# A change to a kernel

A Trainium2 kernel in raw Bass. Each change is traced through the code before it is run; then its result is given, and at the end why.

## The inputs

From the reference program:

~~~python
D_MODEL = 1024
BATCH = 1
SEQ = 1024
DEPTH = 2
DEC_BATCH = 1
DEC_SEQ = 32
PAST_LEN = 512
CHUNK = 64
HEAD_DIM = 64
MIX_WIDTH = D_MODEL
A_WIDTH = MIX_WIDTH // 2
N_HEADS_A = A_WIDTH // HEAD_DIM
N_KV_A = 2
GROUP_A = N_HEADS_A // N_KV_A
KV_WIDTH_A = N_KV_A * HEAD_DIM
WINDOW = 128
WINDOW_CHUNKS = WINDOW // CHUNK
SWA_CACHE = min(WINDOW, PAST_LEN)
ROPE_THETA = 10000.0
R_WIDTH = MIX_WIDTH - A_WIDTH
N_HEADS_R = R_WIDTH // HEAD_DIM
DECAY_LORA = max(32, int(round(1.8 * D_MODEL ** 0.5 / 32)) * 32)
AAA_LORA = max(32, int(round(1.8 * D_MODEL ** 0.5 / 32)) * 32)
GATE_LORA = max(32, int(round(0.6 * D_MODEL ** 0.8 / 32)) * 32)
RWKV_PROJ = 3 * R_WIDTH + DECAY_LORA + AAA_LORA + GATE_LORA
GN_EPS = 6.4e-4
IN_COLS = A_WIDTH + 2 * KV_WIDTH_A + RWKV_PROJ
MEM_LEN = 256
MEM_HEADS = 4
MEM_HEAD_DIM = 128
MEM_WIDTH = MEM_HEADS * MEM_HEAD_DIM
D_FF = -(-8 * D_MODEL // (3 * 256)) * 256
RMS_EPS = 1e-6
NEG_INF = -1e30
N_NORMS = 7
~~~

The reference program's inputs, by name, type and shape:

~~~text
x_prompt: float32 [1, 1024, 1024]
mem_prompt: float32 [1, 256, 1024]
x_sample: float32 [1, 32, 1024]
cache_swa_k: float32 [2, 1, 128, 2, 64]
cache_swa_v: float32 [2, 1, 128, 2, 64]
cache_mem_k: float32 [2, 1, 256, 4, 128]
cache_mem_v: float32 [2, 1, 256, 4, 128]
state_rwkv: float32 [2, 1, 8, 64, 64]
state_shift: float32 [2, 1, 1, 1824]
norm_gains: float32 [2, 7, 1024]
w_in: float32 [2, 1024, 2592]
attn_sink: float32 [2, 8]
shift_mu: float32 [2, 1824]
rwkv_vecs: float32 [2, 6, 512]
rwkv_rk: float32 [2, 8, 64]
rwkv_w2: float32 [2, 64, 512]
rwkv_a2: float32 [2, 64, 512]
rwkv_g2: float32 [2, 160, 512]
w_out: float32 [2, 1024, 1024]
w_mem_q: float32 [2, 1024, 512]
w_mem_kv: float32 [2, 1024, 1024]
w_mem_o: float32 [2, 512, 1024]
w_gate_up: float32 [2, 1024, 5632]
w_down: float32 [2, 2816, 1024]
~~~

## The kernel

This version passes the check below. Parts that the changes do not touch are left out, as marked.

~~~python
from contextlib import ExitStack
import numpy as np
import concourse.bass as bass
from concourse import mybir
F32 = mybir.dt.float32
F32R = mybir.dt.float32r
ALU = mybir.AluOpType
ACT = mybir.ActivationFunctionType
AX = mybir.AxisListType
P = 128
D_MODEL, SEQ, DEC_SEQ, DEPTH, PAST_LEN = 1024, 1024, 32, 2, 512
T = SEQ + DEC_SEQ
CH = 3
CW = T // CH
DB = D_MODEL // P
HEAD, CHUNK, WINDOW = 64, 64, 128
# ... lines 17 to 33 left out
C_ID, C_PERM, C_ONE, C_BD, C_BDM, C_CEN = (i * P for i in range(6))
# ... lines 35 to 38 left out
C_AE = 16 * P
# ... lines 40 to 42 left out
def constants():
# ... lines 44 to 61 left out
    for it in range(4):
        at = C_AE + it * 256
# ... lines 64 to 79 left out
def build(nc, io, ctx):
    def sb(name, shape, dt=F32):
        return ctx.enter_context(nc.sbuf_tensor(name, shape, dt))
    R1 = sb("R1", [P, DB, T])
# ... lines 84 to 87 left out
    WRAW = sb("WRAW", [P, 2, 1024])
    WH, WL = sb("WH", [P, 2, 1024], F32R), sb("WL", [P, 2, 1024], F32R)
    CST = sb("CST", [P, C_COLS])
# ... lines 91 to 95 left out
    AUX = sb("AUX", [P, 1088])
    PS = ctx.enter_context(nc.psum_tensor("PS", [P, 8 * 512], F32))
# ... lines 98 to 102 left out
    def S(name):
        if name.endswith("_psum"):
            name = "product_for_vector" if name in for_vector else "product_for_scalar"
        if name not in sems:
            sems[name] = ctx.enter_context(nc.semaphore(name))
        return sems[name]
    def give(e, *names):
        for name in names:
            e.sem_inc(S(name), 1)
    def bank(b, a=0, z=512):
# ... lines 113 to 123 left out
    def cst(at, w=P):
# ... lines 125 to 133 left out
    SC = r2flat[:, 3 * T:3 * T + 2048].rearrange("p (h k) -> p h k", h=8)
# ... lines 135 to 146 left out
    LTM, XXF = r2flat[:, 3 * T:3 * T + 1536], r2flat[:, 3 * T + 1536:3 * T + 2560]
    T1F = r2flat[:, 3 * T + 2560:3 * T + 3072]
    ATM = AUX[:, 768:1024].rearrange("p (x t) -> p x t", x=2)
    QS = tflat[:, 2560:2816].rearrange("p (x t) -> p x t", x=2)
    w0 = 6 * T
    US = r2flat[:, w0:w0 + 256].rearrange("p (x t) -> p x t", x=2)
    MVS = r2flat[:, w0 + 256:w0 + 512].rearrange("p (x t) -> p x t", x=2)
    ELF = r2flat[:, w0 + 512:w0 + 1536]
# ... lines 155 to 159 left out
    def heads(buf, at, n, tiles):
        return buf[0:n, at:at + 2 * tiles * n].rearrange("p (g t) -> p g t", g=2 * tiles)
    SBD = AUX[:, 0:128]
# ... lines 163 to 168 stand in the diff
    CV = xq[:, 1024:2048].rearrange("p (k d) -> p k d", k=2)
    CKR = xq[:, 2048:3072].rearrange("p (k d) -> p k d", k=2)
# ... lines 171 to 178 left out
    def _(e):
        def weight(slot, src, view=None):
            e.wait_ge(S(f"w_free{slot}"), 1)
            e.sem_inc(S(f"w_free{slot}"), -1)
            dst = WRAW[:, slot, :]
            e.dma_start(view(dst) if view else dst, src).then_inc(S(f"w_full{slot}"), 16)
# ... lines 185 to 190 left out
        with e.Fori(0, DEPTH) as l:
            stream(io["w_mem_kv"], l, 4)
            stream(io["w_in"], l, 2)
            for s in range(2):
                e.wait_ge(S(f"w_free{s}"), 1)
                e.sem_inc(S(f"w_free{s}"), -1)
                for g in range(2):
                    done = "k_part" if g == 0 else f"w_full{s}"
                    e.dma_start(WRAW[:, s, :].rearrange("p (k g n) -> p k g n", k=DB, g=2)[:, :, g, :],
                                w_block(io["w_in"], l, A_WIDTH + s * HEAD, HEAD)).then_inc(S(done), 16)
# ... lines 201 to 237 left out
    def _(e):
# ... lines 239 to 242 left out
        def moved(n=1):
            e.reg_add(due, due, 16 * n)
            e.wait_ge(S("moves"), e.snap(due, min_val=16))
            give(e, "moves_seen")
# ... lines 247 to 266 left out
        with e.Fori(0, DEPTH) as l:
# ... lines 268 to 330 left out
            def level_masks(u):
                _, n, tiles, levels = unit(u)
                mask = lambda at: CST[0:n, at:at + n].unsqueeze(1).broadcast_to([n, 2 * tiles, n])
                lt, xt = heads(LTM, 0, n, tiles), heads(XXF, 512, n, tiles)
                e.wait_ge(S("lt_ready"), 1)
                e.sem_inc(S("lt_ready"), -1)
                for s in range(levels):
                    e.wait_ge(S("elt_free"), 1)
                    e.sem_inc(S("elt_free"), -1)
                    e.tensor_tensor(heads(ELF, (s % 2) * 512, n, tiles), lt, mask(C_LV + s * P), ALU.mult).then_inc(S("elt_ready"), 1)
                    if s == 0:
                        e.tensor_tensor(xt, lt, mask(C_NU), ALU.mult).then_inc(S("pool_done"), 1)
                        e.wait_ge(S("pool_done"), 1)
# ... lines 344 to 367 stand in the diff
                moved()
                give(e, "y_saved")
            e.wait_ge(S("shc_ready"), 1)
            e.sem_inc(S("shc_ready"), -1)
            for g, out in ((0, "new_state_shift_prompt"), (1, "new_state_shift_sample")):
                o = lay(out).rearrange("a b c n -> (a b c) n")
                at = g * 64
                move(o[:, 0:14 * P].rearrange("a (b p) -> (a b) p", p=P), AUX[at:at + 14, 256:384])
                move(o[:, 14 * P:RWKV_PROJ], AUX[at + 14:at + 15, 256:288])
            moved(4)
# ... lines 378 to 404 left out
    def _(e):
        def claim(*banks):
            for b in banks:
                e.wait_ge(S(f"bank{b}"), 1)
                e.sem_inc(S(f"bank{b}"), -1)
        def transposes(items, b, name, base=0):
            claim(b)
            for n, (src, off) in enumerate(items):
                k, m = src.shape
                ins = e.matmul(PS[0:m, b * 512 + off:b * 512 + off + k], src, CST[0:k, C_ID:C_ID + k],
                               is_transpose=True, start=True, stop=True)
            ins.then_inc(S(name), 1)
# ... lines 417 to 452 left out
        with e.Fori(0, DEPTH) as l:
# ... lines 454 to 478 left out
            def att(i, n, slot, parts):
                tok = bass.ds(i, n)
# ... lines 481 to 488 left out
                for hs, h in enumerate(HS):
# ... lines 490 to 492 left out
                    for ks, nk, col in parts:
                        at = 1024 + hs * 256 + col
# ... lines 495 to 534 left out
            def by_token(u):
                t0, n, tiles, _ = unit(u)
                for x in range(tiles):
                    transposes([(R1[:, a, t0 + x * n:t0 + (x + 1) * n], o * P) for o, a in enumerate((0, 2, 3, 4))], x, "tm_psum")
            def scores(u, x):
                t0, n, _, _ = unit(u)
# ... lines 541 to 558 stand in the diff
                e.wait_ge(S("tm_ready"), 1)
                e.sem_inc(S("tm_ready"), -1)
# ... lines 561 to 563 left out
                claim(yb)
                for x in range(tiles):
                    for h in range(2):
                        e.matmul(PS[h * HEAD:(h + 1) * HEAD, yb * 512 + x * n:yb * 512 + (x + 1) * n], bkv(u)[0:n, x, 2, h * HEAD:(h + 1) * HEAD],
                                 heads(LTM, 1024, n, tiles)[:, 2 * x + h, :], start=(x == 0), stop=False, skip_group_check=True)
                claim(3)
                for x in range(tiles):
                    for h in range(2):
                        at = 1536 + x * P + h * HEAD
                        ins = e.matmul(PS[0:n, at:at + HEAD], heads(LTM, 512, n, tiles)[:, 2 * x + h, :], bkv(u)[0:n, x, 2, h * HEAD:(h + 1) * HEAD],
                                       start=True, stop=True)
                ins.then_inc(S("mv_psum"), 1)
            def level_left(u, s):
                _, n, tiles, _ = unit(u)
                e.wait_ge(S("elt_ready"), 1)
# ... lines 579 to 602 stand in the diff
            def solved(u):
                _, n, tiles, _ = unit(u)
# ... lines 605 to 611 stand in the diff
                                       xt[:, 2 * x + h, :], start=True, stop=True)
                ins.then_inc(S("pts_psum"), 1)
                e.wait_ge(S("mv_ready"), 1)
                e.sem_inc(S("mv_ready"), -1)
                claim(3)
                for x in range(tiles):
                    for h in range(2):
                        at = 1536 + x * P + h * HEAD
                        ins = e.matmul(PS[0:n, at:at + HEAD], xt[:, 2 * x + h, :], MVS[0:n, x, h * HEAD:(h + 1) * HEAD], start=True, stop=True)
                ins.then_inc(S("q_psum"), 1)
            def chunk_u(u, c):
# ... lines 623 to 625 left out
                if c == 0:
                    e.wait_ge(S("pq_ready"), 1)
# ... lines 628 to 634 stand in the diff
            def chunk_state(u, c):
                _, n, _, _ = unit(u)
# ... lines 637 to 643 stand in the diff
                _, n, tiles, _ = unit(u)
                yb = (4, 7)[u % 2]
                for x in range(tiles):
                    for h in range(2):
                        ins = e.matmul(PS[h * HEAD:(h + 1) * HEAD, yb * 512 + x * n:yb * 512 + (x + 1) * n], US[0:n, x, h * HEAD:(h + 1) * HEAD],
                                       heads(tflat, 1536 + (u % 2) * 512, n, tiles)[:, 2 * x + h, :], start=False, stop=True, skip_group_check=True)
                ins.then_inc(S("y_psum"), 1)
            with e.Fori(0, PAIRS) as j:
# ... lines 652 to 663 left out
                for c in range(CH):
                    claim(3 + c)
# ... lines 666 to 669 left out
                for c in range(CH):
                    claim(c)
# ... lines 672 to 674 left out
                for c in range(CH):
                    claim(3 + c)
# ... lines 677 to 682 stand in the diff
                    if u > 0:
                        chunk_u(u - 1, 0)
# ... lines 685 to 693 stand in the diff
                        if u > 0 and s < 3:
# ... lines 695 to 701 left out
                def state_out():
                    e.wait_ge(S("state_ready"), 1)
                    e.sem_inc(S("state_ready"), -1)
                    transposes([(SBD, 0)], 0, "sio_psum")
# ... lines 706 to 716 stand in the diff
                    claim(c)
# ... lines 718 to 720 left out
                for c in range(CH):
                    claim(3 + c)
# ... lines 723 to 725 left out
            claim(0)
# ... lines 727 to 820 left out
    def _(e):
        def copy(dst, src):
            return e.copy(dst, src)
# ... lines 824 to 827 left out
        def evac(slot, dst, m=P, cw=CW, ch=CH, name="dense_psum", b0=None, then=True):
# ... lines 829 to 836 left out
                e.sem_inc(S("act_done"), -1)
# ... lines 838 to 840 left out
        def squares(src, n=T):
# ... lines 842 to 852 left out
                e.sem_inc(S("act_done"), -1)
# ... lines 854 to 869 left out
            e.sem_inc(S("act_done"), -1)
# ... lines 871 to 882 left out
        with e.Fori(0, DEPTH) as l:
# ... lines 884 to 888 left out
            e.sem_inc(S("act_done"), -1)
# ... lines 890 to 904 left out
                e.sem_inc(S("act_done"), -1)
# ... lines 906 to 915 left out
            def raw(m=P):
                def dst(c):
# ... lines 918 to 931 left out
            e.sem_inc(S("act_done"), -1)
            e.activation(SG1, SG1, ACT.Sigmoid).then_inc(S("act_done"), 1)
            e.wait_ge(S("act_done"), 1)
            e.sem_inc(S("act_done"), -1)
            e.activation(SG2[0:32, :], SG2[0:32, :], ACT.Sigmoid).then_inc(S("act_done"), 1)
            e.wait_ge(S("act_done"), 1)
            e.sem_inc(S("act_done"), -1)
            def att(i, n, slot, width, kts):
# ... lines 940 to 944 left out
                e.sem_inc(S("act_done"), -1)
# ... lines 946 to 952 left out
                for g in range(4):
# ... lines 954 to 956 left out
                    for kt, nk in enumerate(kts):
                        src = bank(b).rearrange("p (h k q) -> p h k q", h=2, k=2)
# ... lines 959 to 961 left out
                    e.sem_inc(S("act_done"), -1)
# ... lines 963 to 968 left out
                copy(OT[:, :, 0:n], PS[:, 1024:1024 + 4 * n].rearrange("p (a t) -> p a t", a=4)).then_inc(S("act_done"), 1)
                e.wait_ge(S("act_done"), 1)
                e.sem_inc(S("act_done"), -1)
                give(e, "bank2", "ot_ready")
            def keys_out(n):
                e.wait_ge(S("ko_psum"), 1)
                e.sem_inc(S("ko_psum"), -1)
                copy(KO[0:n, :], PS[0:n, 0:P]).then_inc(S("act_done"), 1)
                e.wait_ge(S("act_done"), 1)
                e.sem_inc(S("act_done"), -1)
# ... lines 979 to 984 left out
            for v in range(2):
                e.wait_ge(S("kc_psum"), 1)
                e.sem_inc(S("kc_psum"), -1)
                copy(KR[:, v, 1, :], PS[:, v * 512:v * 512 + P]).then_inc(S("act_done"), 1)
                e.wait_ge(S("act_done"), 1)
                e.sem_inc(S("act_done"), -1)
# ... lines 991 to 997 left out
            def by_token(u):
                _, n, tiles, _ = unit(u)
                for x in range(tiles):
                    e.wait_ge(S("tm_psum"), 1)
                    e.sem_inc(S("tm_psum"), -1)
                    copy(ATM[0:n, x, :], PS[0:n, x * 512:x * 512 + P])
                    copy(bkv(u)[0:n, x, :, :], PS[0:n, x * 512 + P:(x + 1) * 512].rearrange("p (a t) -> p a t", a=3)).then_inc(S("act_done"), 1)
                    e.wait_ge(S("act_done"), 1)
                    e.sem_inc(S("act_done"), -1)
# ... lines 1007 to 1010 left out
                copy(MVS[0:n, 0:tiles, :], PS[0:n, 1536:1536 + tiles * P].rearrange("p (x t) -> p x t", x=tiles)).then_inc(S("act_done"), 1)
                e.wait_ge(S("act_done"), 1)
                e.sem_inc(S("act_done"), -1)
                give(e, "bank3", "mv_ready")
# ... lines 1015 to 1026 stand in the diff
                e.sem_inc(S("pts_psum"), -1)
                copy(PTS[:, 0:tiles, 0:n], PS[:, 1024:1024 + tiles * n].rearrange("p (x t) -> p x t", x=tiles)).then_inc(S("act_done"), 1)
                e.wait_ge(S("act_done"), 1)
                e.sem_inc(S("act_done"), -1)
                give(e, "bank2")
                e.wait_ge(S("q_psum"), 1)
                e.sem_inc(S("q_psum"), -1)
                copy(QS[0:n, 0:tiles, :], PS[0:n, 1536:1536 + tiles * P].rearrange("p (x t) -> p x t", x=tiles)).then_inc(S("act_done"), 1)
                e.wait_ge(S("act_done"), 1)
                e.sem_inc(S("act_done"), -1)
                give(e, "bank3", "pq_ready", "q_ready")
            def outputs(u):
# ... lines 1039 to 1042 left out
                copy(YY[:, t0:t0 + tiles * n], PS[:, yb * 512:yb * 512 + tiles * n]).then_inc(S("act_done"), 1)
                e.wait_ge(S("act_done"), 1)
                e.sem_inc(S("act_done"), -1)
                give(e, f"bank{yb}")
            with e.Fori(0, PAIRS) as j:
# ... lines 1048 to 1059 left out
                    e.sem_inc(S("act_done"), -1)
# ... lines 1061 to 1066 left out
                    e.sem_inc(S("act_done"), -1)
                    give(e, f"bank{c}")
                for c in range(CH):
                    e.wait_ge(S("z_psum"), 1)
                    e.sem_inc(S("z_psum"), -1)
                    copy(GG[:, chunk(c)], bank(3 + c, 0, CW)).then_inc(S("act_done"), 1)
                    e.wait_ge(S("act_done"), 1)
                    e.sem_inc(S("act_done"), -1)
# ... lines 1075 to 1084 left out
                e.sem_inc(S("act_done"), -1)
# ... lines 1086 to 1092 left out
                for u in range(UNITS + 1):
                    by_token(u)
                    levels_left(u)
# ... lines 1096 to 1113 stand in the diff
                    e.sem_inc(S("yc_psum"), -1)
                    copy(TMP[:, 1, chunk(c)], bank(c, 0, CW)).then_inc(S("act_done"), 1)
                    e.wait_ge(S("act_done"), 1)
                    e.sem_inc(S("act_done"), -1)
# ... lines 1118 to 1120 left out
                e.sem_inc(S("act_done"), -1)
# ... lines 1122 to 1127 left out
                    e.sem_inc(S("act_done"), -1)
# ... lines 1129 to 1136 left out
            e.sem_inc(S("act_done"), -1)
# ... lines 1138 to 1141 left out
            for b in range(DB):
                copy(HH[:, b, :], R2[:, b, :]).then_inc(S("hh_ready"), 1)
# ... lines 1144 to 1158 left out
            def mem_keys():
                for kt in range(2):
                    e.wait_ge(S("ckt_psum"), 1)
                    e.sem_inc(S("ckt_psum"), -1)
                    copy(CKT[:, :, kt * P:(kt + 1) * P], bank(6 + kt).rearrange("p (h k) -> p h k", h=4)).then_inc(S("act_done"), 1)
                    e.wait_ge(S("act_done"), 1)
                    e.sem_inc(S("act_done"), -1)
# ... lines 1166 to 1176 left out
                e.sem_inc(S("act_done"), -1)
# ... lines 1178 to 1183 left out
                    e.sem_inc(S("act_done"), -1)
# ... lines 1185 to 1212 left out
                        e.sem_inc(S("act_done"), -1)
# ... lines 1214 to 1237 left out
                e.sem_inc(S("act_done"), -1)
# ... lines 1239 to 1245 left out
    def _(e):
# ... lines 1247 to 1249 left out
            e.tensor_tensor(WL[:, slot, :], WRAW[:, slot, :], WH[:, slot, :].bitcast(F32), ALU.subtract).then_inc(S("dve_done"), 1)
            e.wait_ge(S("dve_done"), 1)
            e.sem_inc(S("dve_done"), -1)
# ... lines 1253 to 1260 left out
            e.tensor_tensor(TMP[:, 2, 0:n], TMP[:, 0, 0:n], TMP[:, 1, 0:n], ALU.add).then_inc(S("dve_done"), 1)
            e.wait_ge(S("dve_done"), 1)
            e.sem_inc(S("dve_done"), -1)
# ... lines 1264 to 1267 left out
                e.tensor_tensor(TMP[:, 2, 0:n], TMP[:, 2, 0:n], TMP[:, b % 2, 0:n], ALU.add).then_inc(S("dve_done"), 1)
                e.wait_ge(S("dve_done"), 1)
                e.sem_inc(S("dve_done"), -1)
# ... lines 1271 to 1276 left out
            e.sem_inc(S("dve_done"), -1)
        def scaled(dst, src, gain, n):
            return e.scalar_tensor_tensor(out=dst, in0=src, scalar=PRM[:, gain:gain + 1], in1=TMP[:, 0, 0:n], op0=ALU.mult, op1=ALU.mult)
        def normed(src, which, n=T):
# ... lines 1281 to 1284 left out
            e.sem_inc(S("dve_done"), -1)
# ... lines 1286 to 1290 left out
                    e.sem_inc(S("dve_done"), -1)
# ... lines 1292 to 1294 left out
                e.tensor_tensor(HL[:, b, 0:n], t(b), HH[:, b, 0:n].bitcast(F32), ALU.subtract).then_inc(S("dve_done"), 1)
                e.wait_ge(S("dve_done"), 1)
                e.sem_inc(S("dve_done"), -1)
# ... lines 1298 to 1303 left out
                e.sem_inc(S("dve_done"), -1)
                e.tensor_tensor(R1[:, b, :], R1[:, b, :], TMP[:, 1 + b % 2, :], ALU.add).then_inc(S("dve_done"), 1)
                e.wait_ge(S("dve_done"), 1)
                e.sem_inc(S("dve_done"), -1)
# ... lines 1308 to 1313 left out
        e.sem_inc(S("dve_done"), -1)
# ... lines 1315 to 1317 left out
            e.tensor_copy(dst, PS[:, 512:1024].rearrange("p (b t) -> p b t", b=4)[:, :, 0:n]).then_inc(S("dve_done"), 1)
            e.wait_ge(S("dve_done"), 1)
            e.sem_inc(S("dve_done"), -1)
# ... lines 1321 to 1335 left out
        with e.Fori(0, DEPTH) as l:
            e.memset(TMP[:, 0, 0:P], 0.0).then_inc(S("dve_done"), 1)
            e.wait_ge(S("dve_done"), 1)
            e.sem_inc(S("dve_done"), -1)
# ... lines 1340 to 1356 left out
                e.sem_inc(S("dve_done"), -1)
                e.tensor_copy(PRAW[0:m, SEQ + 1:SEQ + 2], sh).then_inc(S("dve_done"), 1)
                e.wait_ge(S("dve_done"), 1)
                e.sem_inc(S("dve_done"), -1)
                e.wait_ge(S("praw_ready"), 1)
                e.sem_inc(S("praw_ready"), -1)
                e.tensor_tensor(dst[:, 0:SEQ], PRAW[0:m, 0:SEQ], PRAW[0:m, 1:SEQ + 1], ALU.subtract).then_inc(S("dve_done"), 1)
                e.wait_ge(S("dve_done"), 1)
                e.sem_inc(S("dve_done"), -1)
                e.tensor_tensor(dst[:, SEQ:T], PRAW[0:m, SEQ + 1:T + 1], PRAW[0:m, SEQ + 2:T + 2], ALU.subtract).then_inc(S("dve_done"), 1)
                e.wait_ge(S("dve_done"), 1)
                e.sem_inc(S("dve_done"), -1)
                e.scalar_tensor_tensor(out=dst[:, 0:SEQ], in0=dst[:, 0:SEQ], scalar=mu, in1=PRAW[0:m, 1:SEQ + 1], op0=ALU.mult, op1=ALU.add).then_inc(S("dve_done"), 1)
                e.wait_ge(S("dve_done"), 1)
                e.sem_inc(S("dve_done"), -1)
                e.scalar_tensor_tensor(out=dst[:, SEQ:T], in0=dst[:, SEQ:T], scalar=mu, in1=PRAW[0:m, SEQ + 2:T + 2], op0=ALU.mult, op1=ALU.add).then_inc(S("dve_done"), 1)
                e.wait_ge(S("dve_done"), 1)
                e.sem_inc(S("dve_done"), -1)
            def kept(at, m=P):
                for g, col in ((0, SEQ), (16, T + 1)):
                    e.tensor_copy(at(g), PRAW[0:m, col:col + 1]).then_inc(S("dve_done"), 1)
                    e.wait_ge(S("dve_done"), 1)
                    e.sem_inc(S("dve_done"), -1)
# ... lines 1380 to 1390 left out
            e.sem_inc(S("dve_done"), -1)
            e.memset(VT[:, 1, :], 0.0).then_inc(S("dve_done"), 1)
            e.wait_ge(S("dve_done"), 1)
            e.sem_inc(S("dve_done"), -1)
            def att(i, n, slot, width, mask):
                tok = bass.ds(i, n)
                cs, sn = (x[:, tok].unsqueeze(1).broadcast_to([P, 6, n]) for x in (COS, SIN))
                e.tensor_tensor(RT[:, :, 0:n], R1[:, 0:6, tok], cs, ALU.mult).then_inc(S("dve_done"), 1)
                e.wait_ge(S("dve_done"), 1)
                e.sem_inc(S("dve_done"), -1)
                e.wait_ge(S("swap_psum"), 1)
                e.sem_inc(S("swap_psum"), -1)
                e.tensor_tensor(RU[:, 0:4, 0:n], PS[:, 0:4 * n].rearrange("p (a t) -> p a t", a=4), sn[:, 0:4, :], ALU.mult).then_inc(S("dve_done"), 1)
                e.wait_ge(S("dve_done"), 1)
                e.sem_inc(S("dve_done"), -1)
                e.tensor_tensor(RU[:, 4:6, 0:n], PS[:, 512:512 + 2 * n].rearrange("p (a t) -> p a t", a=2), sn[:, 0:2, :], ALU.mult).then_inc(S("dve_done"), 1)
                e.wait_ge(S("dve_done"), 1)
                e.sem_inc(S("dve_done"), -1)
                give(e, "bank0", "bank1")
                e.tensor_tensor(QR[:, :, 0:n], RT[:, 0:4, 0:n], RU[:, 0:4, 0:n], ALU.add).then_inc(S("dve_done"), 1)
                e.wait_ge(S("dve_done"), 1)
                e.sem_inc(S("dve_done"), -1)
                e.tensor_tensor(KR[:, :, slot, 0:n], RT[:, 4:6, 0:n], RU[:, 4:6, 0:n], ALU.add).then_inc(S("dve_done"), 1)
                e.wait_ge(S("dve_done"), 1)
                e.sem_inc(S("dve_done"), -1)
# ... lines 1416 to 1420 left out
                for g in range(4):
                    e.wait_ge(S("score_psum"), 1)
                    e.sem_inc(S("score_psum"), -1)
                    src = PS[0:n, 1024 + g * 512:1536 + g * 512].rearrange("p (h k) -> p h k", h=2)[:, :, 0:width]
                    dst = SC[0:n, 2 * g:2 * g + 2, 0:width]
                    if mask is None:
                        e.tensor_scalar(dst, src, HEAD ** -0.5, None, ALU.mult).then_inc(S("dve_done"), 1)
                        e.wait_ge(S("dve_done"), 1)
                        e.sem_inc(S("dve_done"), -1)
                        give(e, f"bank{2 + g}")
                    else:
                        e.scalar_tensor_tensor(out=dst, in0=src, scalar=HEAD ** -0.5, in1=mask.unsqueeze(1).broadcast_to([n, 2, width]),
                                                    op0=ALU.mult, op1=ALU.add).then_inc(S("dve_done"), 1)
                        e.wait_ge(S("dve_done"), 1)
                        e.sem_inc(S("dve_done"), -1)
                        give(e, f"bank{2 + g}")
                e.tensor_reduce(ST[0:n, 0:8], s, AX.X, ALU.max).then_inc(S("dve_done"), 1)
# ... lines 1438 to 1442 left out
                e.tensor_scalar(ST[0:n, 16:24], ST[0:n, 8:16], -1.0, None, ALU.mult).then_inc(S("dve_done"), 1)
                e.wait_ge(S("dve_done"), 1)
                e.sem_inc(S("dve_done"), -1)
                e.tensor_tensor(ST[0:n, 32:40], ST[0:n, 40:48], ST[0:n, 8:16], ALU.subtract).then_inc(S("dve_done"), 1)
# ... lines 1447 to 1451 left out
                e.tensor_tensor(ST[0:n, 0:8], ST[0:n, 24:32], ST[0:n, 32:40], ALU.add).then_inc(S("dve_done"), 1)
# ... lines 1453 to 1457 left out
                e.tensor_tensor(s, s, ST[0:n, 0:8].unsqueeze(2).broadcast_to([n, 8, width]), ALU.mult).then_inc(S("dve_done"), 1)
# ... lines 1459 to 1472 left out
            def scores(u, x):
# ... lines 1474 to 1480 stand in the diff
                                m3.unsqueeze(1).broadcast_to([n, 2, 3, n]), ALU.mult)
                e.tensor_tensor(heads(tflat, 1536 + (u % 2) * 512, n, tiles)[:, 2 * x:2 * x + 2, :], src[:, :, 3 * n:4 * n],
# ... lines 1483 to 1489 stand in the diff
                _, n, tiles, _ = unit(u)
# ... lines 1491 to 1507 stand in the diff
                for k in range(0 if s < levels - 1 else 1, 2):
# ... lines 1509 to 1518 stand in the diff
                if c == 0:
                    e.wait_ge(S("q_ready"), 1)
# ... lines 1521 to 1530 stand in the diff
                e.sem_inc(S("dve_done"), -1)
            def chunk_state(u, c):
                ec = 20 + 4 * u + c
                e.wait_ge(S("ds_psum"), 1)
                e.sem_inc(S("ds_psum"), -1)
                for h in range(2):
# ... lines 1537 to 1547 stand in the diff
                e.tensor_copy(PC[:, 0:3], PRM[:, bass.ds(MU_AT + j, 9)][:, 0:9:4]).then_inc(S("dve_done"), 1)
                e.wait_ge(S("dve_done"), 1)
# ... lines 1550 to 1559 left out
                e.tensor_scalar(PC[:, 13:14], PC[:, 6:7], -1.0, 1.0, ALU.mult, ALU.add).then_inc(S("dve_done"), 1)
# ... lines 1561 to 1563 left out
                for b, dst in enumerate((RR, KF, VV)):
# ... lines 1565 to 1570 stand in the diff
                        e.wait_ge(S("dve_done"), 1)
# ... lines 1572 to 1584 left out
                e.tensor_tensor_scan(DD, SEG, DD2, 0.0, ALU.mult, ALU.add).then_inc(S("dve_done"), 1)
# ... lines 1586 to 1594 left out
                e.tensor_tensor(EC[:, 0:16], d[:, :, 63], ST[:, 0:16], ALU.subtract).then_inc(S("dve_done"), 1)
                e.wait_ge(S("dve_done"), 1)
                e.sem_inc(S("dve_done"), -1)
                e.tensor_tensor(EC[:, 0:15], EC[:, 0:15], ST[:, 1:16], ALU.add).then_inc(S("dve_done"), 1)
                e.wait_ge(S("dve_done"), 1)
                e.sem_inc(S("dve_done"), -1)
                e.tensor_tensor(EC[:, 16:17], DD[:, T - 1:T], ST[:, 16:17], ALU.subtract).then_inc(S("dve_done"), 1)
# ... lines 1602 to 1606 left out
                e.tensor_tensor(d, d, ST[:, 0:16].unsqueeze(2).broadcast_to([P, 16, CHUNK]), ALU.subtract).then_inc(S("dve_done"), 1)
                e.wait_ge(S("dve_done"), 1)
                e.sem_inc(S("dve_done"), -1)
                e.tensor_scalar(DD[:, SEQ:T], DD[:, SEQ:T], ST[:, 16:17], None, ALU.subtract).then_inc(S("dve_done"), 1)
                e.wait_ge(S("dve_done"), 1)
                e.sem_inc(S("dve_done"), -1)
                e.tensor_tensor(DD2, DD, DD2, ALU.subtract).then_inc(S("dve_done"), 1)
                e.wait_ge(S("dve_done"), 1)
                e.sem_inc(S("dve_done"), -1)
                e.tensor_scalar(KK, KF, PC[:, 5:6], None, ALU.mult).then_inc(S("dve_done"), 1)
# ... lines 1617 to 1619 left out
                e.tensor_scalar(TMP[:, 1, :], BB, PC[:, 6:7], PC[:, 13:14], ALU.mult, ALU.add).then_inc(S("dve_done"), 1)
                e.wait_ge(S("dve_done"), 1)
                e.sem_inc(S("dve_done"), -1)
                e.tensor_tensor(KF, KF, TMP[:, 1, :], ALU.mult).then_inc(S("dve_done"), 1)
                e.wait_ge(S("dve_done"), 1)
                e.sem_inc(S("dve_done"), -1)
                e.scalar_tensor_tensor(out=TMP[:, 1, :], in0=RR, scalar=PC[:, 12:13], in1=KF, op0=ALU.mult, op1=ALU.mult).then_inc(S("dve_done"), 1)
# ... lines 1627 to 1637 left out
                for c in range(CH):
                    e.wait_ge(S("rk_psum"), 1)
                    e.sem_inc(S("rk_psum"), -1)
                    e.tensor_tensor(BON[:, chunk(c)], VV[:, chunk(c)], bank(3 + c, 0, CW), ALU.mult).then_inc(S("dve_done"), 1)
# ... lines 1642 to 1649 left out
                e.tensor_tensor(KK, KK, TMP[:, 2, :], ALU.mult).then_inc(S("dve_done"), 1)
                e.wait_ge(S("dve_done"), 1)
                e.sem_inc(S("dve_done"), -1)
                e.tensor_tensor(BB, BB, KK, ALU.mult).then_inc(S("dve_done"), 1)
# ... lines 1654 to 1658 left out
                e.tensor_tensor(RR, RR, TMP[:, 0, :], ALU.mult).then_inc(S("dve_done"), 1)
                e.wait_ge(S("dve_done"), 1)
                e.sem_inc(S("dve_done"), -1)
                e.tensor_tensor(KK, KK, TMP[:, 1, :], ALU.mult).then_inc(S("dve_done"), 1)
                e.wait_ge(S("dve_done"), 1)
                e.sem_inc(S("dve_done"), -1)
                e.tensor_tensor(BB, BB, TMP[:, 2, :], ALU.mult).then_inc(S("dve_done"), 1)
                e.wait_ge(S("dve_done"), 1)
                e.sem_inc(S("dve_done"), -1)
# ... lines 1668 to 1673 stand in the diff
                give(e, "state_ready", "til_ready")
                for u in range(UNITS + 1):
                    _, _, tiles, levels = unit(u)
                    if u > 0:
                        chunk_u(u - 1, 0)
# ... lines 1679 to 1687 stand in the diff
                        level_right(u, s)
                        if u > 0 and s < 3:
                            chunk_state(u - 1, s + 1)
                e.wait_ge(S("sin_psum"), 1)
                e.sem_inc(S("sin_psum"), -1)
                e.tensor_scalar(SBD, PS[:, 512:512 + P], EC[:, 37:38], None, ALU.mult).then_inc(S("dve_done"), 1)
                e.wait_ge(S("dve_done"), 1)
                e.sem_inc(S("dve_done"), -1)
                give(e, "bank1", "state_ready")
# ... lines 1697 to 1703 left out
                e.tensor_tensor(YY, TMP[:, 1, :], TMP[:, 2, :], ALU.mult).then_inc(S("dve_done"), 1)
                e.wait_ge(S("dve_done"), 1)
                e.sem_inc(S("dve_done"), -1)
                e.tensor_scalar(YY, YY, PC[:, 7:8], PC[:, 8:9], ALU.mult, ALU.add).then_inc(S("dve_done"), 1)
                e.wait_ge(S("dve_done"), 1)
                e.sem_inc(S("dve_done"), -1)
                e.tensor_tensor(YY, YY, BON, ALU.add).then_inc(S("dve_done"), 1)
                e.wait_ge(S("dve_done"), 1)
                e.sem_inc(S("dve_done"), -1)
                e.tensor_tensor(YY, YY, GG, ALU.mult).then_inc(S("dve_done"), 1)
                e.wait_ge(S("dve_done"), 1)
                e.sem_inc(S("dve_done"), -1)
# ... lines 1716 to 1721 stand in the diff
            e.sem_inc(S("mix_dve"), -1)
            for b in range(DB):
                e.wait_ge(S("hh_ready"), 1)
                e.sem_inc(S("hh_ready"), -1)
                e.tensor_tensor(HL[:, b, :], R2[:, b, :], HH[:, b, :].bitcast(F32), ALU.subtract).then_inc(S("dve_done"), 1)
# ... lines 1727 to 1736 left out
            def cross(i, n):
# ... lines 1738 to 1742 left out
                e.tensor_scalar(ST[0:n, 4:8], ST[0:n, 0:4], -float(P) ** -0.5, None, ALU.mult).then_inc(S("dve_done"), 1)
# ... lines 1744 to 1751 left out
                e.tensor_tensor(CP[0:n, :, :], CP[0:n, :, :], ST[0:n, 0:4].unsqueeze(2).broadcast_to([n, 4, MEM]), ALU.mult).then_inc(S("dve_done"), 1)
# ... lines 1753 to 1757 left out
                e.tensor_tensor(HL[:, 0:4, bass.ds(i, n)], PS[:, 2048:2048 + 4 * n].rearrange("p (h q) -> p h q", h=4),
                                     HH[:, 0:4, bass.ds(i, n)].bitcast(F32), ALU.subtract).then_inc(S("dve_done"), 1)
# ... lines 1760 to 1837 left out
~~~

## The check

Each version is built for the chip and then run in the instruction-level simulator with its race detector on. The run must end, and the outputs must be finite and agree with the reference within bounds. A version can fail by a data race, a semaphore race, a deadlock, NaN or inf, wrong values, a read of memory that it has not written, or a refusal by the build. The simulator fills memory that was never written with NaN and refuses most reads of bytes that still belong to an earlier tile.

## Change 1, to the kernel above

~~~diff
--- before.py
+++ after.py
@@ -163,6 +163,7 @@
     STMP = AUX[:, 128:256]
     SIO = AUX[:, 256:384]
     LW = AUX[:, 384:768]
+    SAMPLE_IN, SAMPLE_OUT = AUX[:, 384:512], AUX[:, 512:640]
     SHC = AUX[:, 1024:1056]
     xq = r2flat[:, 4 * T:8 * T]
     CKT = xq[:, 0:1024].rearrange("p (h k) -> p h k", h=4)
@@ -344,24 +345,27 @@
                         e.sem_inc(S("pool_done"), -1)
                         e.tensor_tensor(xt, xt, mask(C_ID), ALU.add).then_inc(S("xt_ready"), 1)
             with e.Fori(0, PAIRS) as j:
-                def states(name, store):
+                def states(name, buf, store):
                     dram = lay(name).rearrange("a b h v k -> (a b h v) k")
                     for h in range(2):
                         d = dram[bass.ds(j * P + h * HEAD, HEAD), :]
-                        t = SIO[h * HEAD:(h + 1) * HEAD, h * HEAD:(h + 1) * HEAD]
+                        t = buf[h * HEAD:(h + 1) * HEAD, h * HEAD:(h + 1) * HEAD]
                         move(d if store else t, t if store else d)
-                    moved(2)
+                e.wait_ge(S("sin_free"), 1)
+                e.sem_inc(S("sin_free"), -1)
+                states("state_rwkv", SAMPLE_IN, False)
+                moved(2)
+                give(e, "state_in")
                 for u in range(UNITS + 1):
                     level_masks(u)
                 e.wait_ge(S("state_out"), 1)
                 e.sem_inc(S("state_out"), -1)
-                states("new_state_rwkv_prompt", True)
-                states("state_rwkv", False)
-                give(e, "state_in")
+                states("new_state_rwkv_prompt", SIO, True)
                 e.wait_ge(S("state_out"), 1)
                 e.sem_inc(S("state_out"), -1)
-                states("new_state_rwkv_sample", True)
-                give(e, "state_saved")
+                states("new_state_rwkv_sample", SAMPLE_OUT, True)
+                moved(4)
+                give(e, "states_saved")
                 e.wait_ge(S("y_ready"), 1)
                 e.sem_inc(S("y_ready"), -1)
                 move(mix_dram[:, bass.ds(j + 4, 1), :].rearrange("p a t -> p (a t)"), YY)
@@ -541,18 +545,20 @@
                 tok = slice(t0 + x * n, t0 + (x + 1) * n)
                 for h in range(2):
                     p = slice(h * HEAD, (h + 1) * HEAD)
-                    claim(2 + h)
-                    out = PS[0:n, (2 + h) * 512:(2 + h) * 512 + 4 * n].rearrange("p (a t) -> p a t", a=4)
+                    b = 2 + h - 2 * x
+                    claim(b)
+                    out = PS[0:n, b * 512:b * 512 + 4 * n].rearrange("p (a t) -> p a t", a=4)
                     e.matmul(out[:, 0:4:3, :], R1[p, 2, tok], R1[p, 0:2, tok], start=True, stop=True)
                     e.matmul(out[:, 1:3, :], R1[p, 3, tok], R1[p, 0:2, tok], start=True, stop=True).then_inc(S("sm_psum"), 1)
             def low(u):
                 t0, n, tiles, _ = unit(u)
                 for h in range(2):
                     p = slice(h * HEAD, (h + 1) * HEAD)
-                    claim(h)
+                    claim(2 + h)
                     for x in range(tiles):
                         tok = slice(t0 + x * n, t0 + (x + 1) * n)
-                        ins = e.matmul(PS[0:n, h * 512 + x * n:h * 512 + (x + 1) * n], R1[p, 0, tok], R1[p, 2, tok], start=True, stop=True)
+                        at = (2 + h) * 512 + x * n
+                        ins = e.matmul(PS[0:n, at:at + n], R1[p, 0, tok], R1[p, 2, tok], start=True, stop=True)
                     ins.then_inc(S("l_psum"), 1)
             def value_parts(u):
                 _, n, tiles, _ = unit(u)
@@ -579,24 +585,30 @@
                 e.sem_inc(S("elt_ready"), -1)
                 e.wait_ge(S("x_ready"), 1)
                 e.sem_inc(S("x_ready"), -1)
-                claim(2)
-                for g in range(2 * tiles):
-                    ins = e.matmul(PS[0:n, 1024 + g * n:1024 + (g + 1) * n], heads(ELF, (s % 2) * 512, n, tiles)[:, g, :],
-                                   heads(XXF, 0, n, tiles)[:, g, :], start=True, stop=True)
-                ins.then_inc(S("t1_psum"), 1)
+                if s == 0:
+                    claim(2)
+                for x in range(tiles):
+                    for g in (2 * x, 2 * x + 1):
+                        ins = e.matmul(PS[0:n, 1024 + g * n:1024 + (g + 1) * n], heads(ELF, (s % 2) * 512, n, tiles)[:, g, :],
+                                       heads(XXF, 0, n, tiles)[:, g, :], start=True, stop=True)
+                    ins.then_inc(S("t1_psum"), 1)
             def level_right(u, s):
                 _, n, tiles, levels = unit(u)
                 xt, t1 = heads(XXF, 512, n, tiles), heads(T1F, 0, n, tiles)
-                e.wait_ge(S("t1_ready"), 1)
-                e.sem_inc(S("t1_ready"), -1)
                 e.wait_ge(S("xt_ready"), 1)
                 e.sem_inc(S("xt_ready"), -1)
+                if s == 0:
+                    claim(0, 1)
                 if s < levels - 1:
-                    claim(0)
-                    for g in range(2 * tiles):
-                        ins = e.matmul(PS[0:n, g * n:(g + 1) * n], xt[:, g, :], t1[:, g, :], start=True, stop=True)
+                    for x in range(tiles):
+                        e.wait_ge(S("t1_ready"), 1)
+                        e.sem_inc(S("t1_ready"), -1)
+                        for g in (2 * x, 2 * x + 1):
+                            ins = e.matmul(PS[0:n, g * n:(g + 1) * n], xt[:, g, :], t1[:, g, :], start=True, stop=True)
                     ins.then_inc(S("dx_psum"), 1)
-                claim(1)
+                else:
+                    e.wait_ge(S("t1_ready"), tiles)
+                    e.sem_inc(S("t1_ready"), -tiles)
                 for g in range(2 * tiles):
                     ins = e.matmul(PS[0:n, 512 + g * n:512 + (g + 1) * n], t1[:, g, :], xt[:, g, :], start=True, stop=True)
                 ins.then_inc(S("dx_psum"), 1)
@@ -605,7 +617,7 @@
                 xt = heads(XXF, 512, n, tiles)
                 e.wait_ge(S("xt_ready"), 1)
                 e.sem_inc(S("xt_ready"), -1)
-                claim(2)
+                give(e, "bank0", "bank1")
                 for x in range(tiles):
                     for h in range(2):
                         ins = e.matmul(PS[h * HEAD:(h + 1) * HEAD, 1024 + x * n:1024 + (x + 1) * n], ATM[0:n, x, h * HEAD:(h + 1) * HEAD],
@@ -628,7 +640,6 @@
                     e.sem_inc(S("pq_ready"), -1)
                 e.wait_ge(S("state_ready"), 1)
                 e.sem_inc(S("state_ready"), -1)
-                claim(6)
                 e.matmul(PS[a:a + cn, 3072:3072 + P], PTS[:, x, a:a + cn], SBD, start=True, stop=True).then_inc(S("u_psum"), 1)
                 e.matmul(PS[:, yb * 512 + c * CHUNK:yb * 512 + c * CHUNK + cn], SBD, RR[:, t0 + c * CHUNK:t0 + c * CHUNK + cn],
                          start=False, stop=False, skip_group_check=True)
@@ -637,7 +648,6 @@
                 r, x = slice((c % 2) * CHUNK, (c % 2) * CHUNK + min(n, CHUNK)), c // 2
                 e.wait_ge(S("u_ready"), 1)
                 e.sem_inc(S("u_ready"), -1)
-                claim(5)
                 e.matmul(PS[:, 2560:2560 + P], bkv(u)[r, x, 1, :], bkv(u)[r, x, 2, :], start=True, stop=False)
                 e.matmul(PS[:, 2560:2560 + P], bkv(u)[r, x, 0, :], US[r, x, :], start=False, stop=True).then_inc(S("ds_psum"), 1)
             def outputs(u):
@@ -677,6 +687,7 @@
                     e.matmul(bank(3 + c, 0, CW), cst(C_BD), TMP[:, 1, chunk(c)], start=True, stop=True).then_inc(S("rk_psum"), 1)
                 e.wait_ge(S("til_ready"), 1)
                 e.sem_inc(S("til_ready"), -1)
+                claim(5, 6)
                 for u in range(UNITS + 1):
                     _, _, tiles, levels = unit(u)
                     by_token(u)
@@ -685,9 +696,9 @@
                     scores(u, 0)
                     if u > 0:
                         chunk_state(u - 1, 0)
-                    low(u)
                     if tiles == 2:
                         scores(u, 1)
+                    low(u)
                     value_parts(u)
                     for s in range(levels):
                         level_left(u, s)
@@ -706,11 +717,12 @@
                 state_out()
                 e.wait_ge(S("state_in"), 1)
                 e.sem_inc(S("state_in"), -1)
-                transposes([(SIO, 0)], 1, "sin_psum")
+                transposes([(SAMPLE_IN, 0)], 1, "sin_psum")
                 chunk_u(UNITS, 0)
                 chunk_state(UNITS, 0)
                 outputs(UNITS)
                 state_out()
+                give(e, "bank5", "bank6")
                 e.wait_ge(S("yy_ready"), 1)
                 e.sem_inc(S("yy_ready"), -1)
                 for c in range(CH):
@@ -1015,12 +1027,13 @@
             def levels_left(u):
                 _, n, tiles, levels = unit(u)
                 for s in range(levels):
-                    e.wait_ge(S("t1_psum"), 1)
-                    e.sem_inc(S("t1_psum"), -1)
-                    copy(T1F[0:n, 0:2 * tiles * n], PS[0:n, 1024:1024 + 2 * tiles * n]).then_inc(S("act_done"), 1)
-                    e.wait_ge(S("act_done"), 1)
-                    e.sem_inc(S("act_done"), -1)
-                    give(e, "bank2", "t1_ready", "elt_free")
+                    for x in range(tiles):
+                        e.wait_ge(S("t1_psum"), 1)
+                        e.sem_inc(S("t1_psum"), -1)
+                        if x == tiles - 1:
+                            give(e, "elt_free")
+                        w = slice(2 * x * n, 2 * (x + 1) * n)
+                        copy(T1F[0:n, w], PS[0:n, 1024 + w.start:1024 + w.stop]).then_inc(S("t1_ready"), 1)
             def solved(u):
                 _, n, tiles, _ = unit(u)
                 e.wait_ge(S("pts_psum"), 1)
@@ -1096,18 +1109,16 @@
                     if u > 0:
                         outputs(u - 1)
                     solved(u)
-                def state_out():
+                def state_out(dst):
                     e.wait_ge(S("sio_psum"), 1)
                     e.sem_inc(S("sio_psum"), -1)
-                    copy(SIO, PS[:, 0:P]).then_inc(S("act_done"), 1)
+                    copy(dst, PS[:, 0:P]).then_inc(S("act_done"), 1)
                     e.wait_ge(S("act_done"), 1)
                     e.sem_inc(S("act_done"), -1)
                     give(e, "bank0", "state_out")
-                state_out()
+                state_out(SIO)
                 outputs(UNITS)
-                state_out()
-                e.wait_ge(S("state_saved"), 1)
-                e.sem_inc(S("state_saved"), -1)
+                state_out(SAMPLE_OUT)
                 give(e, "yy_ready")
                 for c in range(CH):
                     e.wait_ge(S("yc_psum"), 1)
@@ -1474,7 +1485,7 @@
                 _, n, tiles, _ = unit(u)
                 e.wait_ge(S("sm_psum"), 2)
                 e.sem_inc(S("sm_psum"), -2)
-                src = PS[0:n, 1024:2048].rearrange("p (h c) -> p h c", h=2)
+                src = PS[0:n, 1024 * (1 - x):1024 * (2 - x)].rearrange("p (h c) -> p h c", h=2)
                 dst = LTM[0:n, :].rearrange("p (a c) -> p a c", a=3)[:, :, 0:2 * tiles * n].rearrange("p a (g t) -> p g a t", t=n)
                 m3 = CST[0:n, C_M3:C_M3 + 3 * P].rearrange("p (a t) -> p a t", a=3)[:, :, 0:n]
                 e.tensor_tensor(dst[:, 2 * x:2 * x + 2, :, :], src[:, :, 0:3 * n].rearrange("p h (a t) -> p h a t", a=3),
@@ -1483,7 +1494,7 @@
                                      m3[:, 2, :].unsqueeze(1).broadcast_to([n, 2, n]), ALU.mult).then_inc(S("dve_done"), 1)
                 e.wait_ge(S("dve_done"), 1)
                 e.sem_inc(S("dve_done"), -1)
-                give(e, "bank2", "bank3")
+                give(e, f"bank{2 - 2 * x}", f"bank{3 - 2 * x}")
                 if x == tiles - 1:
                     give(e, "lt_ready", "sm_ready")
             def low(u):
@@ -1491,17 +1502,14 @@
                 e.wait_ge(S("l_psum"), 2)
                 e.sem_inc(S("l_psum"), -2)
                 mask = lambda at: CST[0:n, at:at + n].unsqueeze(1).broadcast_to([n, 2 * tiles, n])
-                src = PS[0:n, 0:1024].rearrange("p (h c) -> p h c", h=2)[:, :, 0:tiles * n].rearrange("p h (x t) -> p x h t", x=tiles)
+                src = PS[0:n, 1024:2048].rearrange("p (h c) -> p h c", h=2)[:, :, 0:tiles * n].rearrange("p h (x t) -> p x h t", x=tiles)
                 dst = heads(XXF, 0, n, tiles)
                 e.tensor_tensor(dst.rearrange("p (x h) t -> p x h t", h=2), src,
                                      mask(C_NL).rearrange("p (x h) t -> p x h t", h=2), ALU.mult).then_inc(S("dve_done"), 1)
                 e.wait_ge(S("dve_done"), 1)
                 e.sem_inc(S("dve_done"), -1)
-                give(e, "bank0", "bank1")
-                e.tensor_tensor(dst, dst, mask(C_ID), ALU.add).then_inc(S("dve_done"), 1)
-                e.wait_ge(S("dve_done"), 1)
-                e.sem_inc(S("dve_done"), -1)
-                give(e, "x_ready")
+                give(e, "bank2", "bank3")
+                e.tensor_tensor(dst, dst, mask(C_ID), ALU.add).then_inc(S("x_ready"), 1)
             def level_right(u, s):
                 _, n, tiles, levels = unit(u)
                 w = 2 * tiles * n
@@ -1509,10 +1517,7 @@
                     xx = XXF[0:n, k * 512:k * 512 + w]
                     e.wait_ge(S("dx_psum"), 1)
                     e.sem_inc(S("dx_psum"), -1)
-                    e.tensor_tensor(xx, xx, PS[0:n, k * 512:k * 512 + w], ALU.subtract).then_inc(S("dve_done"), 1)
-                    e.wait_ge(S("dve_done"), 1)
-                    e.sem_inc(S("dve_done"), -1)
-                    give(e, f"bank{k}", "x_ready" if k == 0 else "xt_ready")
+                    e.tensor_tensor(xx, xx, PS[0:n, k * 512:k * 512 + w], ALU.subtract).then_inc(S(("x_ready", "xt_ready")[k]), 1)
             def chunk_u(u, c):
                 _, n, _, _ = unit(u)
                 r, x = slice((c % 2) * CHUNK, (c % 2) * CHUNK + min(n, CHUNK)), c // 2
@@ -1521,10 +1526,8 @@
                     e.sem_inc(S("q_ready"), -1)
                 e.wait_ge(S("u_psum"), 1)
                 e.sem_inc(S("u_psum"), -1)
-                e.scalar_tensor_tensor(out=US[r, x, :], in0=PS[r, 3072:3072 + P], scalar=-1.0, in1=QS[r, x, :], op0=ALU.mult, op1=ALU.subtract).then_inc(S("dve_done"), 1)
-                e.wait_ge(S("dve_done"), 1)
-                e.sem_inc(S("dve_done"), -1)
-                give(e, "bank6", "u_ready")
+                e.scalar_tensor_tensor(out=US[r, x, :], in0=PS[r, 3072:3072 + P], scalar=-1.0, in1=QS[r, x, :],
+                                       op0=ALU.mult, op1=ALU.subtract).then_inc(S("u_ready"), 1)
                 ec = 20 + 4 * u + c
                 e.tensor_scalar(STMP, SBD, EC[:, ec:ec + 1], None, ALU.mult).then_inc(S("dve_done"), 1)
                 e.wait_ge(S("dve_done"), 1)
@@ -1537,11 +1540,8 @@
                     p, q = slice(h * HEAD, (h + 1) * HEAD), 2560 + h * HEAD
                     ins = e.scalar_tensor_tensor(out=SBD[p, h * HEAD:(h + 1) * HEAD], in0=PS[p, q:q + HEAD], scalar=EC[p, ec:ec + 1],
                                                  in1=STMP[p, h * HEAD:(h + 1) * HEAD], op0=ALU.mult, op1=ALU.add)
-                ins.then_inc(S("dve_done"), 1)
-                e.wait_ge(S("dve_done"), 1)
-                e.sem_inc(S("dve_done"), -1)
-                give(e, "bank5", "state_ready")
-            give(e, "y_saved")
+                ins.then_inc(S("state_ready"), 1)
+            give(e, "y_saved", "states_saved")
             with e.Fori(0, PAIRS) as j:
                 e.wait_ge(S("y_saved"), 1)
                 e.sem_inc(S("y_saved"), -1)
@@ -1565,6 +1565,8 @@
                     shifted(dst, PC[:, b:b + 1], PC[:, 9 + b:10 + b])
                     kept(lambda g: SHC[:, bass.ds(j + (b * 4 + g), 1)])
                     if b == 1:
+                        e.wait_ge(S("states_saved"), 1)
+                        e.sem_inc(S("states_saved"), -1)
                         e.wait_ge(S("wh_ready1"), 1)
                         e.sem_inc(S("wh_ready1"), -1)
                         e.tensor_copy(LW, WRAW[:, 1, 0:3 * P]).then_inc(S("dve_done"), 1)
@@ -1668,6 +1670,10 @@
                 e.tensor_tensor(KF, KF, TMP[:, 2, :], ALU.mult).then_inc(S("dve_done"), 1)
                 e.wait_ge(S("dve_done"), 1)
                 e.sem_inc(S("dve_done"), -1)
+                e.memset(SAMPLE_IN, 0.0).then_inc(S("dve_done"), 1)
+                e.wait_ge(S("dve_done"), 1)
+                e.sem_inc(S("dve_done"), -1)
+                give(e, "sin_free")
                 e.memset(SBD, 0.0).then_inc(S("dve_done"), 1)
                 e.wait_ge(S("dve_done"), 1)
                 e.sem_inc(S("dve_done"), -1)
@@ -1679,9 +1685,9 @@
                     scores(u, 0)
                     if u > 0:
                         chunk_state(u - 1, 0)
-                    low(u)
                     if tiles == 2:
                         scores(u, 1)
+                    low(u)
                     for s in range(levels):
                         if u > 0 and s < 3:
                             chunk_u(u - 1, s + 1)
@@ -1716,6 +1722,8 @@
                 give(e, "y_ready")
             e.wait_ge(S("y_saved"), 1)
             e.sem_inc(S("y_saved"), -1)
+            e.wait_ge(S("states_saved"), 1)
+            e.sem_inc(S("states_saved"), -1)
             give(e, "shc_full")
             barrier(e, "dve")
             e.wait_ge(S("mix_dve"), 1)
~~~

### Trace

1. Hunks in order.
- AUX views: `SAMPLE_IN` = cols 384:512 and `SAMPLE_OUT` = 512:640, both inside `LW` (384:768).
- GpSimd: the sample state loads early into `SAMPLE_IN` after `sin_free`. Both stores share `moved(4)`, then `states_saved`.
- PE `scores`: bank `b = 2 + h - 2 * x`. `low`: banks 2, 3.
- PE `level_left`: `claim(2)` only at s = 0, one `t1_psum` per tile x. `level_right`: `claim(0, 1)` at s = 0, `t1_ready` per tile.
- PE `solved`: `claim(2)` replaced by `give(e, "bank0", "bank1")`.
- PE `chunk_u`, `chunk_state`: per-call claims dropped; `claim(5, 6)` once per j, given back after the last `state_out()`. `low` moved after `scores(u, 1)`. The transpose reads `SAMPLE_IN`.
- ScalarE `levels_left`: one copy per tile, `t1_ready` on the copy, `elt_free` before the last copy. `state_out(dst)`; the `state_saved` wait removed.
- VectorE: new banks in `scores` and `low`; `x_ready`, `xt_ready`, `u_ready`, `state_ready` attached to instructions; `states_saved` waits; a memset of `SAMPLE_IN`, then `sin_free`.

2. Shapes. `unit(u)` is left out. The printed offsets (`XXF` halves of 512, `ec = 20 + 4 * u + c`, four chunks of 64 per unit) fit n = 128, tiles = 2 for prompt units. Then 2·tiles·n = 512 fp32 columns, exactly one bank. The sample unit has tiles = 1.

3. `scores` and `low` banks. For x = 0, PE writes banks 2, 3; VectorE reads `1024 * (1 - 0)` = 1024:2048 and gives bank2, bank3. For x = 1, PE writes banks 0, 1; VectorE reads 0:1024 and gives bank0, bank1. `by_token` holds banks 0, 1 until ScalarE has copied them; its give line is left out and unchanged. `low` claims 2, 3, writes at (2+h)·512 + x·n, and VectorE reads 1024:2048, then gives both. PE and VectorE both run scores 0, scores 1, low. Indices and order agree.

4. Bank 2 in `level_left`, u = 0, s = 0, tiles = 2. PE takes `elt_ready`, `x_ready`, `claim(2)`.
- x = 0: g = 0, 1 write `PS[0:128, 1024:1152]` and `1152:1280`; the second matmul increments `t1_psum` to 1.
- x = 1: g = 2, 3 write `1280:1408` and `1408:1536`. No wait stands between the x = 0 and x = 1 matmuls.
- ScalarE, x = 0: `e.wait_ge(S("t1_psum"), 1)` is met by the first increment. It then issues `copy(T1F[0:n, w], PS[0:n, 1024 + w.start:1024 + w.stop])` with w = 0:256, a read of columns 1024:1280.
- All of 1024:1536 is bank 2, on partitions 0 to 127, so all four quadrants.

5. Does any line keep that copy away from the g = 2, 3 matmuls? The copy waits only for the first increment. The name `t1_psum` maps to a shared product semaphore, still waited at count 1. The x = 1 matmuls wait for nothing from ScalarE: `claim(2)` was taken once before the loop, and `t1_ready` is waited on only in `level_right`, after both tiles are issued. The ScalarE read and the PE writes are therefore unordered in both directions. The columns are disjoint, but the Trainium skill, "PSUM — Partial Sum Buffer", states that two engines on one bank and quadrant at once collide even at different addresses, and that guarding goes by bank × quadrant. In the old code one increment followed all four matmuls and one copy read the whole bank. This is a PSUM bank conflict between PE writes and a ScalarE read, present at every level of every two-tile unit, first at l = 0, j = 0, u = 0, s = 0.

6. Semaphore side of the same split. `t1_psum` can reach 2 before ScalarE decrements. Both increments come from matmuls, which the same page says complete in program order, so the first wait always means x = 0 is done. `t1_ready` likewise receives two increments from ScalarE copies; PE takes 1 + 1, or 2 at the last level. Counts balance at 2 per level. A race detector might object to a wait at 1 with two pending increments from one engine; the printed lines do not settle that.

7. Bank 2 across levels without a claim. `level_left(u, s+1)` follows `level_right(u, s)`, which has consumed both `t1_ready` increments, each fired on completion of a copy. `solved` writes bank 2 after the last level's `wait_ge(t1_ready, tiles)`; ScalarE gives bank2 after the `PTS` copy. One claim, one give. `elt_free` is given after the last `t1_psum` wait, when all matmuls reading `ELF` are done. `T1F` rewritten at s+1: the level-s readers are matmuls that precede the one incrementing `t1_psum`.

8. Banks 0, 1 in `level_right`. Bank 0 at s+1 is written after `x_ready` from the k = 0 subtract, taken in `level_left(s+1)`. Bank 1 at s+1 is written after `xt_ready` from the k = 1 subtract. `solved` waits the last `xt_ready` before giving both banks. VectorE reads bank 0 while PE writes bank 1, a different bank.

9. Banks 5, 6 held from `til_ready` to the last `state_out()` of each j. Bank 6 is rewritten in `chunk_u(c+1)` after `state_ready`, and PE took `u_ready` from the VectorE read in `chunk_state(c)`. Bank 5 is rewritten after `u_ready(c+1)`, which follows PE's `state_ready` wait from the bank 5 readers. VectorE reads `SBD` in `chunk_u` after `u_psum`, which follows `state_ready` through PE. The h = 0 instruction in `chunk_state` carried no increment before either. `claim(5, 6)` follows `rk_psum` on bank 5, whose give is left out; the give at the end restores both to 1.

10. `SAMPLE_IN`, `SAMPLE_OUT` over `LW`. The memset comes after ScalarE consumed the products that use `LW`; those lines are partly left out. The memset fills all 128 × 128, the DMA writes the diagonal blocks after `sin_free`, and PE reads after `state_in`. `SAMPLE_OUT` is written by ScalarE, stored after `state_out`, and the next `LW` copy waits `states_saved`. That semaphore gets 1 + PAIRS gives and PAIRS + 1 takes per layer. `state_out` can reach 2, both from ScalarE in order. `SIO` is rewritten at j+1 only after VectorE passed `states_saved`. DMA counts are 2 + 4 + 1 per j, as in the old 2 + 2 + 2 + 1.

11. Weighing. Bank and semaphore counts balance, so no hang is expected, and the operands stay legal for their engines. The one fault that holds on every schedule is step 5: ScalarE's read of bank 2, columns 1024:1280, is unordered with PE's writes to 1280:1536. It is met in the first unit, ahead of the state stores. A semaphore complaint on `t1_psum` (step 6) is only possible and ranks second. The version is expected to fail with a PSUM bank conflict reported as a data race.

Verdict before the run: it fails with a data race (chance of passing: 12 in 100).

### Result

The version failed with a data race.

~~~text
PsumBankConflict: PSUM bank conflict (core 0): Activation READ(PS) and the earlier PE WRITE(PS) both use PSUM bank 2, partitions 0-31, and nothing orders them: the earlier instruction is PE instruction #1688 and engine Activation is only synchronized with PE instructions through #1686.
Prior Instruction I-2485 :  PE Matmult out=[dt.float32@PS_set+1408:[[4096, 128], [1, 128]]] in=[dt.float32@R2_set+5088:[[8448, 128], [1, 128]], dt.float32@R2_set+7232:[[8448, 128], [1, 128]]] start_tensor_calc=True stop_tensor_calc=True tile_size=(128, 128) tile_position=(0, 0)  update:S[product_for_scalar]++1
Current Instruction I-5700 : ACT TensorCopy out=[dt.float32@R2_set+5728:[[8448, 128], [1, 256]]] in=[dt.float32@PS_set+1024:[[4096, 128], [1, 256]]]  update:S[t1_ready]++1
~~~

## Trying a fix

Step 5 found this. PE #1688 writes columns 1408:1536 (g = 3); Activation, synchronized through #1686, reads 1024:1280 (x = 0). Both use bank 2. Tile 1 needs its own bank; bank 3, next needed in `solved`, preserves the per-tile split.

~~~diff
--- before.py
+++ after.py
@@ -587,8 +587,9 @@
                 e.sem_inc(S("x_ready"), -1)
                 if s == 0:
-                    claim(2)
+                    claim(2, 3)
                 for x in range(tiles):
                     for g in (2 * x, 2 * x + 1):
-                        ins = e.matmul(PS[0:n, 1024 + g * n:1024 + (g + 1) * n], heads(ELF, (s % 2) * 512, n, tiles)[:, g, :],
+                        at = 1024 + x * 512 + (g - 2 * x) * n
+                        ins = e.matmul(PS[0:n, at:at + n], heads(ELF, (s % 2) * 512, n, tiles)[:, g, :],
                                        heads(XXF, 0, n, tiles)[:, g, :], start=True, stop=True)
                     ins.then_inc(S("t1_psum"), 1)
@@ -626,5 +627,4 @@
                 e.wait_ge(S("mv_ready"), 1)
                 e.sem_inc(S("mv_ready"), -1)
-                claim(3)
                 for x in range(tiles):
                     for h in range(2):
@@ -1034,5 +1034,6 @@
                             give(e, "elt_free")
                         w = slice(2 * x * n, 2 * (x + 1) * n)
-                        copy(T1F[0:n, w], PS[0:n, 1024 + w.start:1024 + w.stop]).then_inc(S("t1_ready"), 1)
+                        at = 1024 + x * 512
+                        copy(T1F[0:n, w], PS[0:n, at:at + 2 * n]).then_inc(S("t1_ready"), 1)
             def solved(u):
                 _, n, tiles, _ = unit(u)
~~~

ScalarE reads tile 0 in bank 2 while PE writes tile 1 in bank 3. The `t1_ready` waits order later writes to both. Bank 3 is claimed once after the `MVS` copy and given after the `QS` copy, so dropping the claim in `solved` balances. That copy likely sits in ScalarE's `by_token`, before `levels_left`; otherwise the claim deadlocks. A fault in the state buffers may have been hidden, but passing is more likely. Chance of passing: 77 in 100.

The patched version passed the check.

The run confirms that separate banks remove the conflict and that the counts for bank 3 balance; it does not test each edit alone, and the patched version was not run on a chip. The patch cures the fault and keeps the per-tile split. `claim(2, 3)` makes tile 0, and the one-tile unit, wait for bank 3 too. One `t1_psum` increment after both tiles, with one wait for it before ScalarE's copies, would also order them, without the split; that was not run. The place of the `MVS` copy was a guess, because the lines before it are left out; that the run ended bears it out.

## Why change 1 failed

The deciding rule is in the Trainium skill, "PSUM — Partial Sum Buffer": two engines on one bank and quadrant at once collide even at disjoint columns. Before the change, a single `t1_psum` increment followed all the matmuls of a level, so ScalarE's copy could not start while PE still wrote the bank. A chip would be harmed when the accesses overlap: that page reports a collision error and mostly wrong data for the reader (not run on a chip).

The trace in hindsight. Steps 4 and 5 decided it; which unit and level the message means is not named, likely the first.

Step 2 inferred n = 128 from offsets because `unit` is left out; the message's 128-column matmul and 256-column copy confirm it. Steps 3, 9 and 10 rested partly on left-out lines. The doubt in step 6 is settled: an increment that a `wait_ge` did not count is safe when it is ordered after the one that was counted, and PE's matmuls complete in program order. The patched version keeps two `t1_psum` increments per level of a two-tile unit against waits at 1 and draws no complaint. It also keeps the bank 0, 1, 5, 6 handling and the `SAMPLE_IN` and `SAMPLE_OUT` lines of steps 8 to 10.

To carry over. When one completion signal after a group of matmuls is split into one signal per tile so that the copy starts early, check which PSUM bank and quadrant the later tiles still write. Disjoint columns of the bank being read are not enough; each tile needs its own bank or quadrant, or a wait.
